# A change to a kernel

A Trainium2 kernel in Tile. Each change is traced through the code before it is run; then its result is given, and at the end why.

## The inputs

From the reference program:

~~~python
D_MODEL = 1024
BATCH = 1
SEQ = 512
DEPTH = 2
N_MIXERS = 2
N_SSD_LAYERS = (DEPTH + 1) // 2
N_HGRN_LAYERS = DEPTH // 2
SSD_EXPAND = 2
SSD_D_INNER = SSD_EXPAND * D_MODEL
SSD_HEAD_DIM = 64
SSD_N_HEADS = SSD_D_INNER // SSD_HEAD_DIM
SSD_N_GROUPS = 4
SSD_HEADS_PER_GROUP = SSD_N_HEADS // SSD_N_GROUPS
SSD_D_STATE = 128
SSD_CONV_WIDTH = 4
SSD_CHUNK = 128
SSD_BC_DIM = SSD_N_GROUPS * SSD_D_STATE
SSD_CONV_DIM = SSD_D_INNER + 2 * SSD_BC_DIM
SSD_IN_DIM = SSD_D_INNER + SSD_CONV_DIM + SSD_N_HEADS
HGRN_EXPAND = 128
HGRN_N_HEADS = D_MODEL // HGRN_EXPAND
HGRN_HEAD_V = D_MODEL // HGRN_N_HEADS
HGRN_CHUNK = 64
HGRN_IN_DIM = 4 * D_MODEL
D_FF = 4 * D_MODEL
PLE_DIM = 256
DEEPNORM_ALPHA = (2.0 * DEPTH) ** 0.25
DEEPNORM_BETA = (8.0 * DEPTH) ** -0.25
LN_EPS = 1e-5
RMS_EPS = 1e-5
kernel_name = "hybrid_ssd_hgrn2_deepnorm_trunk"
~~~

The reference program's inputs, by name, type and shape:

~~~text
x: float32 [1, 512, 1024]
p: float32 [2, 1, 512, 256]
ssd_w_in: float32 [1, 1024, 5152]
ssd_conv_w: float32 [1, 4, 3072]
ssd_conv_b: float32 [1, 3072]
ssd_dt_bias: float32 [1, 32]
ssd_a_log: float32 [1, 32]
ssd_d: float32 [1, 32]
ssd_norm_w: float32 [1, 2048]
ssd_w_out: float32 [1, 2048, 1024]
hgrn_w_in: float32 [1, 1024, 4096]
hgrn_lower_bounds: float32 [1, 1024]
hgrn_norm_w: float32 [1, 128]
hgrn_w_out: float32 [1, 1024, 1024]
ln_g: float32 [2, 2, 1024]
ln_b: float32 [2, 2, 1024]
mlp_w1: float32 [2, 1024, 4096]
mlp_w2: float32 [2, 4096, 1024]
ple_w_proj: float32 [2, 256, 1024]
ple_w_gate: float32 [2, 1024, 1024]
~~~

## The kernel

This version passes the check below. Parts that the changes do not touch are left out, as marked.

~~~python
from contextlib import ExitStack
import numpy as np
import concourse.bass as bass
from concourse import mybir
from concourse._compat import with_exitstack
F32 = mybir.dt.float32
F32R = mybir.dt.float32r
U8 = mybir.dt.uint8
AF = mybir.ActivationFunctionType
ALU = mybir.AluOpType
PSUM = bass.MemoryType.PSUM
P = 128
T = 512
NCH = 4
D = 1024
DI = 2048
NG = 4
FF = 4096
PLE = 256
ALPHA = 4.0 ** 0.25
EPS = 1e-5
LEAD = 100
RAWS = 3
FIRST = 1000
SOON = 40
EARLY = 60
PERIODS = ("TTTTTTTT",) + 3 * ("TTQTQTQTQTQTQTQ",) + ("QQQQQQQ",)
SUMS = (60, 300, 300, 300)
JOBS = "q2 q3 v2 q4 q5 q6 q7 v3 o".split()
FILL = (2.94, 1.15, 1.35, 1.95, 2.22)
VALUE_SUMS = 60
STEPS = (2.0, 2.0, 1.4, 1.33)
AHEAD = 6.0
READY = 4
LAST = 0.78
CONSTS = dict(ident=P, triu=P, eps=1, convw=96, convb=24, dskip=16, snw=16, dtc=2, hlb=8, hnw=1)
@with_exitstack
def trunk(ctx: ExitStack, tc, a):
    nc = tc.nc
    pool = lambda name, bufs, **kw: ctx.enter_context(tc.tile_pool(name=name, bufs=bufs, **kw))
    cpool = pool("consts", 1)
    raws = pool("raws", RAWS)
# ... lines 43 to 49 left out
    psj = pool("psj", 4, space=PSUM)
# ... lines 51 to 54 left out
    def nm(s):
        uid[0] += 1
        return f"{s}_{uid[0]}"
    def mk(p, shape, tag, dt=F32, **kw):
        return p.tile(list(shape), dt, tag=tag, name=nm(tag), **kw)
    def f32(t):
        return t.bitcast(F32)
    two = dict(xs=2, sz=2, cv=2, cm=2, cbm=2)
    mlp = dict(r=8, blk=2, sg=2)
    bufs = dict(ssd=dict(two, ss=2), mlp0=mlp, hgrn=dict(two, xs=4, sz=4, cv=4, y=2, pv=2, btok=2, sc=2, scb=2, qd=2), mlp1=mlp)
    phase = []
    def begin(name):
        if phase:
            phase[1].__exit__(None, None, None)
            phase.clear()
        phase.append(tc.tile_pool(name=name, bufs=1, reuse_waits="tile"))
        phase.append(phase[0].__enter__())
        phase.reverse()
        phase.append(bufs[name])
    def tmp(tag, shape, dt=F32):
        return mk(phase[0], shape, tag, dt, bufs=phase[2].get(tag, 1))
    def bank(p, tag):
        return mk(p, [P, T], tag)
    def bc(ap, axis, n):
        v = ap.unsqueeze(axis)
        shape = list(v.shape)
        shape[axis] = n
        return v.to_broadcast(shape)
    def unit(src, lead=LEAD):
        n = src.shape[1]
        with tc.high_priority(offset=lead):
            raw = mk(raws, [P, 1024], "raw")
            nc.sync.dma_start(raw[:, :n], src)
        return split(raw[:, :n], lead)
    def split(f, lead=LEAD):
        n = f.shape[1]
        with tc.high_priority(offset=lead):
            hi = mk(whip, [P, 1024], "whi", F32R)
            nc.scalar.copy(hi[:, :n], f)
            lo = mk(wlop, [P, 1024], "wlo", F32R)
            nc.vector.tensor_sub(lo[:, :n], f, f32(hi[:, :n]))
        return hi, lo
    def mm3(out, sh, sl, mh, ml, start, stop, **kw):
        nc.tensor.matmul(out, sh, mh, start=start, stop=False, **kw)
        nc.tensor.matmul(out, sh, ml, start=False, stop=False, **kw)
        nc.tensor.matmul(out, sl, mh, start=False, stop=stop, **kw)
    class Split:
        def __init__(self, n):
            self.hi = [mk(b8, [P, 4, T], "b8", F32R) for _ in range((n + 3) // 4)]
            self.lo = [mk(b8, [P, 4, T], "b8", F32R) for _ in range((n + 3) // 4)]
        def h(self, k, sl=slice(0, T)):
            return self.hi[k // 4][:, k % 4, sl]
        def l(self, k, sl=slice(0, T)):
            return self.lo[k // 4][:, k % 4, sl]
    def project(src, xs, ps, m=P, tok=slice(0, T)):
        hi, lo = src
        for k in range(8):
            c = slice(k * m, (k + 1) * m)
            mm3(ps[:m, tok], hi[:, c], lo[:, c], xs.h(k, tok), xs.l(k, tok), k == 0, k == 7)
# ... lines 114 to 119 left out
        ps = bank(psm, "pm")
# ... lines 121 to 125 left out
        slots = [acc[:, k, :].rearrange("p (a t) -> p a t", a=2) for k in range(4)]
# ... lines 127 to 142 left out
    cols, at = {}, 0
# ... lines 144 to 156 left out
    def ln_params(i):
        g = mk(w4, [P, D], "a")
        b = mk(w4, [P, D], "b")
        nc.sync.dma_start(g, a["ln"][2 * i : 2 * i + 1, :].to_broadcast([P, D]))
        nc.sync.dma_start(b, a["ln"][2 * i + 1 : 2 * i + 2, :].to_broadcast([P, D]))
        return g, b
    def layer_norm(i, c, gb, sums=None):
# ... lines 164 to 166 left out
        if sums is None:
# ... lines 168 to 170 left out
            nc.vector.bn_aggr(mv, st.rearrange("p a b -> p (a b)"))
            nc.scalar.activation(sd, mv[:, 1:2], AF.Sqrt, bias=eps)
        else:
            nc.vector.tensor_scalar(mv[:, 0:1], sums[:, c, 0:1], sums[:, c, 1:2], -1.0 / D, ALU.add, ALU.mult)
            sq = mk(sm, [P, 2], "lnsq")
            for h in range(2):
                nc.scalar.activation(
                    tmp("cbm" if i == 2 else "sg", [P, T]), src[:, h * 512 : (h + 1) * 512], AF.Square, bias=mv[:, 0:1], accum_out=sq[:, h : h + 1]
                )
            nc.vector.tensor_add(mv[:, 1:2], sq[:, 0:1], sq[:, 1:2])
            nc.scalar.activation(sd, mv[:, 1:2], AF.Sqrt, scale=1.0 / D, bias=eps)
        rs = mk(sm, [P, 1], "lnrs")
        nc.vector.reciprocal(rs, sd)
# ... lines 184 to 186 left out
    def transpose_split(src, dst, c):
        sl = slice(c * P, (c + 1) * P)
        for q in range(2):
# ... lines 190 to 198 left out
            yield
    def out_part(units, n, xs, c, h, first, scale, last=False, sums=None):
        sl = slice(c * P, (c + 1) * P)
        ps = bank(psj, "pj")
# ... lines 203 to 207 left out
        with tc.high_priority(offset=SOON if last else 0):
            if scale is not None:
                nc.vector.scalar_tensor_tensor(d, ps, scale[:, c : c + 1], d, ALU.mult, ALU.add)
            elif first:
                nc.vector.scalar_tensor_tensor(d, d, ALPHA, ps, ALU.mult, ALU.add)
            elif sums is not None:
                nc.vector.tensor_tensor_reduce(d, ps, d, 1.0, 0.0, ALU.add, ALU.add, sums[:, c, h : h + 1])
            else:
                nc.vector.tensor_add(d, ps, d)
    def out_project(w, xs, first, after=None, turned=None, sums=None, scale=None):
        if after is not None:
            units = [unit(w[i]) for i in range(4)]
            for c in range(NCH):
                for h in range(2):
                    out_part(units[2 * h : 2 * h + 2], 4, xs, c, h, first, scale, True, sums)
                after(c)
                for _ in turned(c):
                    pass
        else:
            for h in range(2):
                units = [unit(w[2 * h + i]) for i in range(2)]
                for c in range(NCH):
                    out_part(units, 4, xs, c, h, first, scale)
    def norm(i):
        gb = ln_params(i)
        h_s = Split(8)
        sums = mk(sm, [P, NCH, 2], "lnsum") if i else None
        def chunk(c):
            with tc.high_priority(offset=SOON if c < 2 or i % 2 == 0 else 0):
                layer_norm(i, c, gb, sums)
        return h_s, chunk, lambda c: transpose_split(acc[:, c, :], h_s, c), sums
# ... lines 239 to 241 left out
        def put(name, f):
            hi, lo = blk[name][:, 0, ks, :], blk[name][:, 1, ks, :]
            nc.scalar.copy(hi, f)
            nc.vector.tensor_sub(lo, f, f32(hi))
# ... lines 246 to 258 left out
        def load(i, u, src):
            t[i][u] = tmp("r", [P, 1024])
            nc.sync.dma_start(t[i][u], src)
# ... lines 262 to 273 left out
    def block_product(w, blk, lead, first, after=None, turns=None, sums=None):
# ... lines 275 to 277 left out
        def product(x, f, name, start, i, j, turns=None):
# ... lines 279 to 282 left out
            for c in range(2):
                ps = banks[name][c]
                sl = slice(c * P, (c + 1) * P)
                for k in range(4):
# ... lines 287 to 290 left out
                    if turns and (c, k) in ((0, 3), (1, 1)):
                        next(turns)
                d = acc[:, 2 - 2 * i + c, j * 512 : (j + 1) * 512]
                with tc.high_priority(offset=SOON if after else 0):
# ... lines 295 to 317 left out
    def mlp_and_gate(layer, h_s, last):
        w1, w2 = a[f"w1_{layer}"], a[f"w2_{layer}"]
        blocks = {}
        def hidden(g):
# ... lines 322 to 326 left out
            for p in range(2):
                tiles = [4 * (2 * g + r) + 2 * p + i for r in range(2) for i in range(2)]
                us = []
                if g == p == 0:
                    for m in tiles:
                        us.append((unit(w1[m]), bank(psj, "pj")))
                        project(us[-1][0], h_s, us[-1][1], tok=slice(0, 256))
                zs = []
                for r in range(2):
                    z = mk(w4, [P, 2, T], "ab"[r])
                    for i in range(2):
# ... lines 338 to 344 left out
                        if i == 1:
                            nc.scalar.activation(z, z, AF.Square)
                            zs.append(z)
                            if r == 1:
                                half_blocks(blocks[g], *zs, p)
                        yield
        for g, period in enumerate(PERIODS):
            if g < 4:
                tiles = hidden(g)
            if g > 0:
# ... lines 355 to 362 left out
                w = [[[w2[8 * g - 8 + 4 * i + 2 * j + u] for u in range(2)] for j in range(2)] for i in range(2)]
                products = block_product(w, blocks.pop(g - 1), SUMS[g - 1], g == 1, *((after, turned(0), sums) if g == 4 else ()))
            for op in period:
                next(tiles if op == "T" else products)
        x_n = None if last else Split(8)
        rows = None if last else [tmp("blk", [P, 2, 4, 256]) for _ in range(2)]
        late = []
        def turn(h, c):
            sl = slice(c * P, (c + 1) * P)
            pt = bank(pst, "pt")
            for j in range(4):
                nc.tensor.transpose(pt[:, j * P : (j + 1) * P], acc[:, c, h * 512 + j * P : h * 512 + (j + 1) * P], ident)
            v = pt.rearrange("p (j t) -> p j t", j=4)
            hh = x_n.hi[h][:, :, sl]
            nc.scalar.copy(hh, v)
            nc.scalar.copy(rows[c // 2][:, h, :, c % 2 * P : (c % 2 + 1) * P], v)
            nc.vector.tensor_sub(x_n.lo[h][:, :, sl], v, f32(hh))
        pps = {}
        def proj(c, pu, chunk=None, cs=slice(0, T)):
            ps = pps[c] = bank(*((psj, "pj") if c > 1 and pps else (psy, "py%d" % (c % 2))))
            sl = slice(c * P, (c + 1) * P) if chunk is None else slice(chunk * P, (chunk + 1) * P)
            for k in range(2):
                ks = slice(k * 512 + cs.start, k * 512 + cs.stop)
                mm3(ps[:, cs], p_s[0][:, k, sl], p_s[1][:, k, sl], pu[0][:, ks], pu[1][:, ks], k == 0, k == 1)
        for h in range(2):
            pu = unit(a[f"wp_{layer}"][h])
            gu = [unit(a[f"wg_{layer}"][4 * h + j]) for j in range(4)]
            for c in range(NCH):
                sl = slice(c * P, (c + 1) * P)
                if h == c == 0:
                    turns = turned(1)
                    for i in range(NCH):
                        proj(i, pu)
                        if i in (1, 2):
                            next(turns)
                end = last and h == 1 and c == NCH - 1
                if h == 1 and not end:
# ... lines 400 to 403 left out
                for k in range(8):
                    ks = slice((k % 2) * 512, (k % 2 + 1) * 512)
                    mm3(pg, h_s.h(k, sl), h_s.l(k, sl), gu[k // 2][0][:, ks], gu[k // 2][1][:, ks], k == 0, k == 7)
                    if turns and k in (2, 5):
                        next(turns)
                nc.scalar.activation(sg, pg, AF.Sigmoid)
                for i in range(2 if end else 1):
                    n = 256 if end else 512
                    cs = slice(i * n, (i + 1) * n)
                    if end:
                        proj(i, pu, c, cs)
                    pp = pps.pop(i if end else c)[:, cs]
                    nc.vector.tensor_mul(sg[:, cs], pp, sg[:, cs])
                    fs = slice(h * 512 + i * n, h * 512 + (i + 1) * n)
                    d = acc[:, c, fs]
                    nc.vector.tensor_add(d, sg[:, cs], d)
                    if last:
                        nc.sync.dma_start(a["out"][c * P : (c + 1) * P, fs], d)
                while late:
                    late.pop(0)()
                if not last:
                    late.append(lambda h=h, c=c: turn(h, c))
        return x_n, rows, late
    def values4(xs, rows, late):
        w = [[[a["whvg"][4 * j + 2 * i + u] for u in range(2)] for j in range(2)] for i in range(2)]
        t1, t2, t3, t4 = weight_sums(w, VALUE_SUMS, nc.vector)
        a11, a12, a21, a22 = (rows[i][:, j] for i in range(2) for j in range(2))
        res = [[mk(w4, [P, 2, T], "ab"[i]) for i in range(2)] for _ in range(2)]
        def put(f):
            t = mk(b8, [P, 2, 4, 256], "b8", F32R)
            nc.scalar.copy(t[:, 0], f)
            nc.vector.tensor_sub(t[:, 1], f, f32(t[:, 0]))
            return lambda k, c: tuple(t[:, i, k, c * P : (c + 1) * P] for i in range(2))
        def part(i, j):
            sl = lambda c: slice((2 * i + c) * P, (2 * i + c + 1) * P)
            return lambda k, c: (xs.h(4 * j + k, sl(c)), xs.l(4 * j + k, sl(c)))
        def product(x, us, banks, start, drain):
            for c in range(2):
                for k in range(4):
                    hi, lo = us[k // 2]
                    ks = slice(k % 2 * T, (k % 2 + 1) * T)
                    mm3(banks[c], *x(k, c), hi[:, ks], lo[:, ks], start and k == 0, k == 3, skip_group_check=True)
                with tc.high_priority(offset=SOON):
                    drain(c, banks[c])
        def first(i, j):
            return lambda c, ps: nc.scalar.copy(res[j][i][:, c], ps)
        def more(i, j):
            return lambda c, ps: nc.vector.tensor_add(res[j][i][:, c], ps, res[j][i][:, c])
        pair = lambda: [bank(psj, "pj") for _ in range(2)]
        sums = lambda t: [split(v) for v in t]
# ... lines 454 to 472 left out
        for j in range(2):
            for i in range(2):
                g = res[j][i][:, :, 256:]
                nc.scalar.activation(g, g, AF.Silu)
            made["vg", j] = res[j]
    ps = bank(psj, "pj")
    first = [bank(psy, "py0"), bank(psy, "py1"), bank(psj, "pj"), bank(psj, "pj")]
# ... lines 480 to 501 left out
    ab = row("xs")
    nc.scalar.activation(ab, pre, AF.Abs, bias=dtb)
    nc.scalar.activation(ab, ab, AF.Exp, scale=-1.0)
    vb = row("sz")
    nc.vector.tensor_scalar(vb, pre, dtb, 0.0, ALU.add, ALU.max)
    up = row("cv")
    nc.vector.tensor_scalar_add(up, ab, 1.0)
    r1 = row("cbm")
# ... lines 510 to 524 left out
    for c in range(NCH):
        nc.sync.dma_start(csd[:, c * P : (c + 1) * P], cs[32 * c : 32 * c + 32])
    wt = row("sz")
    nc.scalar.activation(wt, cs, AF.Exp, scale=-1.0, bias=cs[:, P - 1 : P])
    nc.vector.tensor_mul(wt, wt, dt)
    def dt_tail():
        pt = bank(pst, "pt")
        for i, src in enumerate((dt, cs, wt)):
            nc.tensor.transpose(pt[:, i * P : (i + 1) * P], src, ident)
        t = mk(cpool, [P, 3, NCH, 32], "toks")
        nc.vector.tensor_copy(t, pt[:, : 3 * P].rearrange("p (i c h) -> p i c h", i=3, c=NCH))
        return t[:, 0], t[:, 2], t[:, 1]
    def conv_silu(ps, i, out):
        cv = tmp("cv", [P, T])
        nc.scalar.activation(cv, ps, AF.Identity, scale=convw[:, i, 3:4], bias=convb[:, i : i + 1])
        for k in range(3):
            d = 3 - k
            nc.vector.scalar_tensor_tensor(cv[:, d:], ps[:, : T - d], convw[:, i, k : k + 1], cv[:, d:], ALU.mult, ALU.add)
        nc.scalar.activation(out, cv, AF.Silu)
    wssd = a["wssd"]
    def projected(i):
        if i < 4:
            return first[i]
        ps = bank(psj, "pj")
        project(unit(wssd[i - 4]), x_s, ps)
        return ps
    def bc_group(g):
        bcm = []
        for which in range(2):
            ps = projected(10 * g + which)
            t = tmp(("bm", "cm")[which], [P, T])
            conv_silu(ps, 16 + 4 * which + g, t)
            bcm.append(t)
        return bcm
    def bc_prep(bcm):
# ... lines 560 to 575 left out
    def xz(j):
        ps = projected(10 * (j // 4) + 2 + 2 * (j % 4))
        xs = tmp("xs", [P, T])
        conv_silu(ps, j, xs)
        if j == 1:
            toks.extend(dt_tail())
        ps = projected(10 * (j // 4) + 3 + 2 * (j % 4))
        sz = tmp("sz", [P, T])
        nc.scalar.activation(sz, ps, AF.Silu)
        return xs, sz
    def core(j, xs, sz, y, toks, btok, cbm, cm, ss=None):
        dt_tok, w_tok, cs_tok = toks
        csb = mk(w4, [P, 2, T], "a")
        nc.sync.dma_start(csb, bass.AP(tensor=csd.tensor, offset=csd.offset + 2 * j * T, ap=[[0, P], [T, 2], [1, T]]))
        pt = bank(pst, "pt")
        for c in range(NCH):
            nc.tensor.transpose(pt[:, c * P : (c + 1) * P], xs[:, c * P : (c + 1) * P], ident)
        xdt = tmp("xdt", [P, 8, 64])
        v = pt.rearrange("p (c h q) -> p (c h) q", c=NCH, h=2)
        xdt4 = xdt.rearrange("p (c h) q -> p c h q", c=NCH)
        hs = slice(2 * j, 2 * j + 2)
        ptv = pt.rearrange("p (c h q) -> p c h q", c=NCH, h=2)
        xw = tmp("xw", [P, 3, 2, 64])
        nc.vector.tensor_mul(xw, ptv[:, 0:3], bc(w_tok[:, 0:3, hs], 3, 64))
        nc.vector.tensor_mul(xdt4, ptv, bc(dt_tok[:, :, hs], 3, 64))
        pst_ = bank(psm, "pm")
        for c in range(3):
            nc.tensor.matmul(
                pst_[:, c * P : (c + 1) * P], btok[:, c, :], xw[:, c].rearrange("p h q -> p (h q)"), start=True, stop=True
            )
        cd = mk(sm, [P, 2, NCH], "cd")
        nc.scalar.activation(cd, csb.rearrange("p h (c l) -> p h c l", c=NCH)[:, :, :, P - 1], AF.Exp)
        pv = tmp("pv", [P, 3, 2, 64])
        stv = pst_[:, : 3 * P].rearrange("p (c h q) -> p c h q", c=3, h=2)
        nc.vector.tensor_copy(pv[:, 0], stv[:, 0])
        for c in range(1, 3):
            nc.vector.tensor_mul(pv[:, c], pv[:, c - 1], bc(cd[:, :, c], 2, 64))
            nc.vector.tensor_add(pv[:, c], stv[:, c], pv[:, c])
        m = mk(w4, [P, 2, T], "b")
        for r in range(2):
            for c in range(NCH):
                sl = slice(c * P, (c + 1) * P)
                nc.vector.tensor_scalar(
                    m[:, r, sl], csb[:, r, sl], cs_tok[:, c, 2 * j + r : 2 * j + r + 1], 0.0, ALU.subtract, ALU.min
                )
        nc.scalar.activation(m, m, AF.Exp)
        nc.vector.tensor_mul(m, m, bc(cbm, 1, 2))
        ecs = tmp("ecs", [P, 3 * P])
        for r in range(2):
            rs = slice(64 * r, 64 * r + 64)
            nc.scalar.activation(ecs[rs], csb[rs, r, P:], AF.Exp)
        yd = bank(psy, "py0")
        for c in range(NCH):
            sl = slice(c * P, (c + 1) * P)
            for r in range(2):
                nc.tensor.matmul(
                    yd[64 * r : 64 * r + 64, sl], xdt[:, 2 * c + r, :], m[:, r, sl], start=True, stop=True
                )
        ri = None if ss is None else rms_group(ss)
        yo = bank(psy, "py1")
        for c in range(1, NCH):
            nc.tensor.matmul(
                yo[:, c * P : (c + 1) * P],
                pv[:, c - 1].rearrange("p h q -> p (h q)"),
                cm[:, c * P : (c + 1) * P],
                start=True,
                stop=True,
            )
        nc.vector.scalar_tensor_tensor(y, xs, dskip[:, j : j + 1], yd, ALU.mult, ALU.add)
        nc.vector.tensor_mul(ecs, yo[:, P:], ecs)
        nc.vector.tensor_add(y[:, P:], y[:, P:], ecs)
        nc.vector.tensor_mul(y, y, sz)
        return ri
    def sq_sum(y, ss):
        sq = tmp("ss" if ss is None else "sq", [P, T])
        nc.scalar.activation(sq, y, AF.Square)
        if ss is None:
            return sq
        nc.vector.tensor_add(ss, ss, sq)
        return ss
    def rms_group(ss):
        pr = bank(pst, "pt")
        for c in range(NCH):
            for r in range(0, P, 64):
                nc.tensor.matmul(
                    pr[r : r + 64, 64 * c : 64 * c + 64], ss[:, c * P + r : c * P + r + 64], ones_s, start=True, stop=True
                )
        ri = mk(sm, [P, NCH], "ri")
        nc.scalar.activation(ri, pr[:, : 64 * NCH].rearrange("p (c n) -> p c n", c=NCH)[:, :, 0], AF.Sqrt, bias=eps)
        nc.vector.reciprocal(ri, ri)
        return ri
    def ssd_out(g, s, ri, *after):
        out_project(a["wso"][4 * g : 4 * g + 4], s, False, *after, scale=ri)
    pend = None
    ys = None
    bcm = None
    prep = None
    outs = []
    for j in range(17):
        nbcm = bc_group(j // 4) if j % 4 == 0 and j < 16 else None
        cur = xz(j) if j < 16 else None
        if j == 4:
            nc.sync.dma_start(acc, a["x"])
            for c in range(NCH):
                nc.vector.tensor_scalar(acc[:, c, :], acc[:, c, :], ALPHA, None, ALU.mult)
        if pend is not None:
            i = j - 1
            if i % 4 == 0:
                ys = Split(4)
                ss = None
                prep = bc_prep(bcm)
            y = tmp("y", [P, T])
            due = bool(outs) and (i % 4 == 1 or i == 15) and i != 13
            ri = core(i, *pend, y, toks, *prep, outs[0][2] if due else None)
            w = snw[:, i : i + 1]
            nc.scalar.activation(ys.h(i % 4), y, AF.Copy, scale=w)
            nc.vector.scalar_tensor_tensor(ys.l(i % 4), y, w, f32(ys.h(i % 4)), ALU.mult, ALU.subtract)
            ss = sq_sum(y, ss)
            if i % 4 == 3:
                outs.append((i // 4, ys, ss))
            if due:
                ssd_out(*outs.pop(0)[:2], ri)
        if nbcm is not None:
            bcm = nbcm
        pend = cur
    h_s, *after = norm(0)
    g, s, ss = outs.pop(0)
    ssd_out(g, s, rms_group(ss), *after)
    begin("mlp0")
    x_s, rows, late = mlp_and_gate(0, h_s, False)
    made = {}
    with tc.manual_schedule(engines={mybir.EngineType.PE}):
        values4(x_s, rows, late)
    begin("hgrn")
    lmask = mk(cpool, [P, 8, 32], "lmask", U8)
    lmf = mk(raws, [P, 1024], "raw")[:, :256].rearrange("p (m l) -> p m l", m=8)
    nc.sync.dma_start(lmf, a["lmask"])
    nc.vector.tensor_copy(lmask, lmf)
    scs = [tmp("sc", [P, NCH, P]) for _ in range(2)]
    scbs = [tmp("scb", [P, NCH, 32]) for _ in range(2)]
    for t in scs + scbs:
        nc.gpsimd.memset(t, 0.0)
    lb0 = mk(cpool, [P, 8], "lb0")
    nc.vector.tensor_sub(lb0, hlb, hlb)
    nc.scalar.activation(lb0, lb0, AF.Exp)
    lbr = mk(cpool, [P, 8], "lbr")
    nc.vector.reciprocal(lbr, lb0)
    nc.vector.tensor_mul(lb0, lb0, lbr)
    lb = mk(cpool, [P, 8], "lb")
    nc.vector.tensor_sub(lb, lb0, lb0)
    lbc = mk(cpool, [P, 8], "lbc")
    nc.vector.tensor_scalar(lbc, lb, -1.0, 1.0, ALU.mult, ALU.add)
    sources = []
    raised, ready = [], []
    def lift():
        if sources:
            raw = mk(raws, [P, 1024], "raw")
            with tc.high_priority(offset=LEAD):
                nc.sync.dma_start(raw, sources.pop(0))
            raised.append(raw)
    def feed(n=1):
        while n and raised and len(ready) < READY:
            ready.append(split(raised.pop(0), 0))
            lift()
            n -= 1
    def take():
        if not ready:
            feed()
        return ready.pop(0)
    def vg(i):
        pss = {}
        units = []
        res = [mk(w4, [P, 2, T], "ab"[half]) for half in range(2)]
        for j, c in ((j, c) for j in range(4) for c in range(NCH)):
            if j == len(units):
                units.append(take())
            if j == 0:
                pss[c] = bank(psj, "pj")
            hi, lo = units[j]
            sl = slice(c * P, (c + 1) * P)
            for k in range(2):
                ks = slice(k * 512, (k + 1) * 512)
                x = x_s.h(2 * j + k, sl), x_s.l(2 * j + k, sl)
                mm3(pss[c], *x, hi[:, ks], lo[:, ks], j + k == 0, j == 3 and k == 1)
                yield 0.65
            if j == 3:
                nc.scalar.copy(res[c // 2][:, c % 2], pss[c])
        for r in res:
            nc.scalar.activation(r[:, :, 256:], r[:, :, 256:], AF.Silu)
        made["vg", i] = res
    def qf(h):
        ps = []
        for w in range(2):
            hi, lo = take()
            ps.append(bank(psj, "pj"))
            for k in range(8):
                c = slice(k * P, (k + 1) * P)
                mm3(ps[w], hi[:, c], lo[:, c], x_s.h(k), x_s.l(k), k == 0, k == 7)
                yield 0.65
            if w == 0:
                q = tmp("xs", [P, T])
                nc.scalar.copy(q, ps[0])
        f = tmp("sz", [P, T])
        nc.scalar.activation(f, ps[1], AF.Sigmoid)
        nc.scalar.activation(f, f, AF.Identity, scale=lbc[:, h : h + 1], bias=lb[:, h : h + 1])
        kk = tmp("cv", [P, T])
        nc.scalar.activation(kk, ps[1], AF.Sigmoid, scale=-1.0)
        nc.scalar.activation(kk, kk, AF.Copy, scale=lbc[:, h : h + 1])
        made["qf", h] = q, f, kk
    def out0():
        for h in range(2):
            units = [take() for i in range(2)]
            for c in range(NCH):
                sl = slice(c * P, (c + 1) * P)
                ps = bank(psj, "pj")
                for k in range(4):
                    hi, lo = units[k // 2]
                    ks = slice((k % 2) * 512, (k % 2 + 1) * 512)
                    mm3(ps, halves[0].h(k, sl), halves[0].l(k, sl), hi[:, ks], lo[:, ks], k == 0, k == 3)
                    yield 0.65
                d = acc[:, c, h * 512 : (h + 1) * 512]
                nc.vector.scalar_tensor_tensor(d, d, ALPHA, ps, ALU.mult, ALU.add)
    for job in ["q0", "q1"] + JOBS:
        name, n = {"v": ("whvg", 4), "q": ("whq", 2), "o": ("who", 4)}[job[0]]
        sources += [a[name][n * int(job[1:] or 0) + j] for j in range(n)]
    def background():
        yield from qf(0)
        yield from qf(1)
        for job in JOBS:
            yield from {"v": vg, "q": qf}[job[0]](int(job[1])) if job != "o" else out0()
    bg = background()
    credit = [0.0]
    def need(*key):
        while key not in made:
            next(bg)
        return made[key]
    def fill(n):
        credit[0] += n
        while credit[0] > 0:
            n = next(bg, None)
            if n is None:
                return
            credit[0] -= n
    def blocks32(t):
        return t.rearrange("p (b u) -> p b u", u=32)
    def distant(near, qd, tot, u):
        sv = qd.rearrange("p k (s f u) -> p k s f u", f=4, u=u)
        tv = tot.rearrange("p (k s f) -> p k s f", k=T // 32, f=4)
        v2 = near[:, :, 64:80].rearrange("p k (s t u) -> p k s t u", t=2, u=u)
        v3 = near[:, :, 80:].rearrange("p k (s u) -> p k s u", u=u)
        for t in range(2):
            nc.vector.tensor_mul(v2[:, :, :, t], sv[:, :, :, 2 + t], bc(tv[:, :, :, 1 + t], 3, u))
        nc.vector.tensor_mul(v3, v2[:, :, :, 1], bc(tv[:, :, :, 1], 3, u))
    def enter_heads(h0):
        R = range(2)
        q, f, kk = ([need("qf", h0 + r)[n] for r in R] for n in range(3))
        near = [tmp("qd", [P, T // 32, 88]) for r in R]
        qd = [t[:, :, 32:64] for t in near]
        for r in R:
            nc.vector.tensor_mul(qd[r], blocks32(q[r]), blocks32(f[r]))
            distant(near[r], qd[r], f[r], 1)
        for r in R:
            nc.scalar.copy(near[r][:, :, :32], blocks32(q[r]))
        made["core", h0] = q, f, kk, near, qd
    def hcore(h0, s, i0):
        R = range(2)
        q, f, kk, near, qd = made.pop(("core", h0))
        py = lambda r: bank(psy, "py%d" % r)
        tokens = lambda c, b: (slice(b, b + 32), slice(c * P + b, c * P + b + 32))
        tot = f
        tots = [tmp("y", [P, T]) for r in R]
        toff = 0
        wide = {0: 0, 2: 32}
        keep = lambda to, mask, pc: nc.vector.copy_predicated(to, bc(mask, 1, NCH), pc)
        byblock = lambda t: t.rearrange("p (c b u) -> p c b u", c=NCH, u=32)
        for m in range(5):
            half = 1 << m
            if m in wide:
                pcs = [py(r) for r in R]
            for r in R:
                if m not in wide and m < 4:
                    continue
                n = 88 - wide[m] if m in wide else 16
                for c in range(NCH):
                    for b in range(0, P, 32):
                        bs, ts = tokens(c, b)
                        if m in wide:
                            at, qs = n * c, near[r][:, ts.start // 32, wide[m] :]
                        else:
                            at, qs = 224 + n * c, qd[r][:, ts.start + 16 : ts.stop]
                        nc.tensor.matmul(pcs[r][bs, at : at + n], kk[r][:, ts], qs, start=True, stop=True)
            nb = T // (2 * half)
            nt = []
            for r in R:
                kv = kk[r].rearrange("p (b two u) -> p b two u", two=2, u=half)
                tv = tot[r].rearrange("p (b two) -> p b two", two=2)
                nc.vector.tensor_mul(kv[:, :, 0, :], kv[:, :, 0, :], bc(tv[:, :, 1], 2, half))
                if m < 4:
                    old = qd[r].rearrange("p k (s two u) -> p k s two u", two=2, u=half)
                    new = old if m < 3 else q[r].rearrange("p (k s two u) -> p k s two u", k=T // 32, two=2, u=half)
                    ta = tot[r].rearrange("p (k s two) -> p k s two", k=T // 32, two=2)[:, :, :, 0]
                    nc.vector.tensor_mul(new[:, :, :, 1], old[:, :, :, 1], bc(ta, 3, half))
                    if m == 3:
                        nc.scalar.copy(new[:, :, :, 0], old[:, :, :, 0])
                        qd[r] = q[r]
                else:
                    qv = qd[r].rearrange("p (b two u) -> p b two u", two=2, u=half)
                    nc.vector.tensor_mul(qv[:, :, 1, :], qv[:, :, 1, :], bc(tv[:, :, 0], 2, half))
                nt.append(tots[r][:, toff : toff + nb])
                nc.vector.tensor_mul(nt[r], tv[:, :, 0], tv[:, :, 1])
            toff += nb
            tot = nt
            if m == 4:
                far = [t.rearrange("p k l -> p (k l)")[:, : 96 * NCH].rearrange("p (c d u) -> p c d u", c=NCH, u=32) for t in near]
                for r in R:
                    qv, tv = byblock(qd[r]), tot[r].rearrange("p (c b) -> p c b", c=NCH)
                    nc.vector.tensor_mul(far[r][:, :, :2], qv[:, :, 2:], bc(tv[:, :, 1:3], 3, 32))
                    nc.vector.tensor_mul(far[r][:, :, 2], far[r][:, :, 1], bc(tv[:, :, 1], 2, 32))
            if m == 1:
                for r in R:
                    distant(near[r], qd[r], tot[r], 4)
            for r in R if m not in wide else ():
                sc, scb, pc = scs[r], scbs[r], pcs[r]
                if m < 4:
                    w = m - 1
                    n = 88 - wide[w]
                    u = 1 << w
                    pc = pc[:, : n * NCH].rearrange("p (c l) -> p c l", c=NCH)
                    if w == 0:
                        keep(scb, lmask[:, 0], pc[:, :, :32])
                    pc = pc[:, :, 32 - wide[w] :]
                    m0 = 1 + 3 * (w // 2)
                    keep(scb, lmask[:, m0], pc[:, :, :32])
                    sv = scb.rearrange("p c (s f u) -> p c s f u", f=4, u=u)
                    mv = lmask.rearrange("p m (s f u) -> p m s f u", f=4, u=u)
                    v2 = pc[:, :, 32:48].rearrange("p c (s t u) -> p c s t u", t=2, u=u)
                    for t in range(2):
                        keep(sv[:, :, :, 2 + t], mv[:, m0 + 1, :, 2 + t], v2[:, :, :, t])
                    keep(sv[:, :, :, 3], mv[:, m0 + 2, :, 3], pc[:, :, 48:].rearrange("p c (s u) -> p c s u", u=u))
                elif m == 4:
                    pc = pc[:, 224:288].rearrange("p (c l) -> p c l", c=NCH)
                    keep(scb[:, :, 16:], lmask[:, 7, 16:], pc)
                    for b in range(0, P, 32):
                        bs = slice(b, b + 32)
                        nc.scalar.copy(sc[bs, :, bs], scb[bs])
            if m not in wide:
                feed()
                yield FILL[0] * STEPS[m // 2]
        row = lambda k, odd: 32 * (3 - k if odd else k)
        first = lambda k: 288 + 128 * (k == 2)
        runs = [[(0, 0), (0, 2)], [(1, 0), (1, 2), (2, 1), (2, 3)], [(2, 0), (2, 2), (1, 1), (1, 3)], [(0, 1), (0, 3)]]
        runs = [[(k, c, b) for k, c in run for b in range(k + 1, 4)] for run in runs]
        for r in R:
            qv = byblock(qd[r])
            for group in zip(*runs):
                for k, c, b in group:
                    g, at, s0 = row(k, c % 2), first(k) + 32 * ((3 - k) * (c // 2) + b - k - 1), c * P + 32 * k
                    qs = qv[:, c, b] if b == k + 1 else far[r][:, c, 2 if k == 0 and b == 3 else b - 2]
                    nc.tensor.matmul(pcs[r][g : g + 32, at : at + 32], kk[r][:, s0 : s0 + 32], qs, start=True, stop=True)
        nt = []
        for r in R:
            kv, tv = byblock(kk[r]), tot[r].rearrange("p (c b) -> p c b", c=NCH)
            wv = tots[r][:, toff : toff + 2 * NCH].rearrange("p (c b) -> p c b", c=NCH)
            nt.append(tots[r][:, toff + 2 * NCH : toff + 3 * NCH])
            nc.vector.tensor_mul(wv[:, :, 1], tv[:, :, 2], tv[:, :, 3])
            nc.vector.tensor_mul(wv[:, :, 0], tv[:, :, 1], wv[:, :, 1])
            nc.vector.tensor_mul(kv[:, :, :2], kv[:, :, :2], bc(wv, 3, 32))
            nc.vector.tensor_mul(kv[:, :, 2], kv[:, :, 2], bc(tv[:, :, 3], 2, 32))
            nc.vector.tensor_mul(nt[r], tv[:, :, 0], wv[:, :, 0])
        heads = [t.rearrange("p (c b) -> p c b", c=NCH)[:, :, 0] for t in tot]
        tot = nt
        def settle(r):
            qv = byblock(qd[r])
            nc.vector.tensor_mul(qv[:, :, 1], qv[:, :, 1], bc(heads[r], 2, 32))
            nc.vector.tensor_mul(qv[:, :, 2:], far[r][:, :, 0::2], bc(bc(heads[r], 2, 2), 3, 32))
            for k in range(3):
                for odd in range(2):
                    g, n = row(k, odd), 96 - 32 * k
                    pc = pcs[r][g : g + 32, first(k) : first(k) + 2 * n].rearrange("p (c l) -> p c l", c=2)
                    nc.scalar.copy(scs[r][32 * k : 32 * k + 32, odd::2, 32 * (k + 1) :], pc)
        yield FILL[0] * STEPS[3]
        kt = []
        for r in R:
            pt = bank(pst, "pt")
            for c in range(3):
                nc.tensor.transpose(pt[:, c * P : (c + 1) * P], kk[r][:, c * P : (c + 1) * P], ident)
            kt.append(tmp("btok", [P, 3, P]))
            nc.scalar.copy(kt[r], pt[:, : 3 * P].rearrange("p (c k) -> p c k", c=3))
            settle(1 - r)
            if r:
                feed()
            yield FILL[1]
        res = need("vg", h0 // 2)
        v = lambda c, r: res[c // 2][:, c % 2, r * P : (r + 1) * P]
        sg = lambda c, r: res[c // 2][:, c % 2, 256 + r * P : 256 + (r + 1) * P]
        sv = []
        for r in R:
            pss = py(1) if r else bank(psm, "pm")
            for c in range(3):
                nc.tensor.matmul(pss[:, c * P : (c + 1) * P], kt[r][:, c, :], v(c, r), start=True, stop=True)
            sv.append(tmp("pv", [P, 3, P]))
            nc.scalar.copy(sv[r][:, 0], pss[:, 0:P])
            for c in range(1, 3):
                nc.vector.scalar_tensor_tensor(
                    sv[r][:, c], sv[r][:, c - 1], tot[r][:, c : c + 1], pss[:, c * P : (c + 1) * P], ALU.mult, ALU.add
                )
            yield FILL[2]
        if h0 < 6:
            enter_heads(h0 + 2)
        feed()
        os = []
        for r in R:
            po = py(r)
            for c in range(NCH):
                sl = slice(c * P, (c + 1) * P)
                nc.tensor.matmul(po[:, sl], scs[r][:, c, :], v(c, r), start=True, stop=c == 0)
                if c:
                    nc.tensor.matmul(po[:, sl], qd[r][:, sl], sv[r][:, c - 1, :], start=False, stop=True)
            ms = mk(sm, [P, NCH], "hms")
            o = tmp("cbm", [P, NCH, P])
            for c in range(NCH):
                nc.scalar.activation(o[:, c, :], po[:, c * P : (c + 1) * P], AF.Square, accum_out=ms[:, c : c + 1])
            nc.scalar.activation(ms, ms, AF.Sqrt, scale=1.0 / P, bias=eps)
            ri = mk(sm, [P, NCH], "hri")
            nc.vector.reciprocal(ri, ms)
            for c in range(NCH):
                nc.vector.scalar_tensor_tensor(
                    o[:, c, :], po[:, c * P : (c + 1) * P], ri[:, c : c + 1], sg(c, r), ALU.mult, ALU.mult
                )
            os.append(o)
            yield FILL[3]
        for r in R:
            pt = bank(pst, "pt")
            for c in range(NCH):
                nc.tensor.transpose(pt[:, c * P : (c + 1) * P], os[r][:, c, :], ident)
            nc.scalar.activation(s.h(i0 + r), pt, AF.Copy, scale=hnw[:, 0:1])
            nc.vector.scalar_tensor_tensor(s.l(i0 + r), pt, hnw[:, 0:1], f32(s.h(i0 + r)), ALU.mult, ALU.subtract)
            feed()
            yield FILL[4]
    halves = []
    with tc.manual_schedule(engines={mybir.EngineType.PE, mybir.EngineType.Activation, mybir.EngineType.DVE}):
        for _ in range(RAWS):
            lift()
        feed(3)
        for h in range(0, 8, 2):
            if h % 4 == 0:
                halves.append(Split(4))
            if h == 0:
                enter_heads(0)
                fill(AHEAD)
            scale = 1.0 if h < 6 else LAST
            for n in hcore(h, halves[-1], h % 4):
                fill(n * scale)
        for _ in bg:
            pass
    h_s, *after = norm(2)
    out_project(a["who"][4:8], halves[1], False, *after)
    begin("mlp1")
    mlp_and_gate(1, h_s, True)
    phase[1].__exit__(None, None, None)
def _levels():
    i = np.arange(P)
    out = np.zeros((P, 8, 32), np.float32)
    s, l = i[:, None] % 32, i[None, :32]
    out[:, 0, :] = s == l
    for n, u in ((1, 1), (4, 4)):
        for d in range(3):
            out[:, n + d, :] = (s // u == l // u - d - 1) & (s // (4 * u) == l // (4 * u))
    out[:, 7, :] = (s < 16) & (l >= 16)
    return out
def _tiles_m(w):
    k, m = w.shape
    return np.ascontiguousarray(w.reshape(k // P, P, m // P, P).transpose(2, 1, 0, 3)).reshape(m // P, P, k)
def _tiles_g(w):
    k = w.shape[0]
    v = w.reshape(k // 512, 2, 2, P, 2, 512).transpose(0, 4, 1, 3, 2, 5)
    return np.ascontiguousarray(v).reshape(k // 128, P, D)
def _tiles_h(w):
    k = w.shape[0]
    v = w.reshape(k // 256, 2, P, 2, 512).transpose(3, 0, 2, 1, 4)
    return np.ascontiguousarray(v).reshape(k // 128, P, D)
def _tiles_vg(wv, wg):
    v = np.stack([wv, wg]).reshape(2, 4, 2, P, 4, 256).transpose(4, 1, 3, 2, 0, 5)
    return np.ascontiguousarray(v).reshape(16, P, 1024)
def _cols(v):
    return np.ascontiguousarray(v.reshape(-1, P).T)
def _rows(v):
    return np.ascontiguousarray(v.reshape(-1, P, v.shape[1]).transpose(1, 0, 2))
def kernel(**inputs):
    import concourse.bacc as _bacc
    import concourse.tile as _tile
    from concourse.bass_utils import run_bass_kernel_spmd as _run
    g = {k: np.asarray(v) for k, v in inputs.items()}
    f = np.float32
    x = g["x"][0]
    w = g["ssd_w_in"][0]
    wz, wx, wbc, wdt = w[:, :DI], w[:, DI : 2 * DI], w[:, 2 * DI : 2 * DI + D], w[:, 2 * DI + D :]
    tz, tx, tbc = _tiles_m(wz), _tiles_m(wx), _tiles_m(wbc)
    order = []
    for i in range(4):
        order += [tbc[i], tbc[4 + i]]
        for j in range(4 * i, 4 * i + 4):
            order += [tx[j], tz[j]]
    early = np.stack([t.reshape(P, 8, P) for t in order[:4]], axis=2).reshape(P, 8, T)
    wh = g["hgrn_w_in"][0]
    hq, hf, hv, hg = (wh[:, i * D : (i + 1) * D] for i in range(4))
    tq, tf = _tiles_m(hq), _tiles_m(hf)
    cw = g["ssd_conv_w"][0]
    dtc = np.tile(np.stack([g["ssd_dt_bias"][0], g["ssd_a_log"][0]], axis=1), (4, 1))
    consts = {
        "ident": np.eye(P, dtype=f),
        "triu": np.triu(np.ones((P, P), f)),
        "eps": np.full((P, 1), EPS, f),
        "convw": np.ascontiguousarray(cw.T.reshape(24, P, 4).transpose(1, 0, 2)).reshape(P, 96),
        "convb": _cols(g["ssd_conv_b"][0]),
        "dskip": _cols(np.repeat(g["ssd_d"][0], 64)),
        "snw": _cols(g["ssd_norm_w"][0]),
        "dtc": dtc,
        "hlb": _cols(g["hgrn_lower_bounds"][0]),
        "hnw": g["hgrn_norm_w"][0].reshape(P, 1),
    }
    lng, lnb = g["ln_g"].reshape(4, D), g["ln_b"].reshape(4, D)
    arrays = {
        "x": np.ascontiguousarray(x.reshape(NCH, P, D).transpose(1, 0, 2)),
        "xw": np.ascontiguousarray(np.stack([_rows(x.T), early], axis=2).transpose(1, 0, 2, 3)),
        "wdt": np.ascontiguousarray(wdt.reshape(8, P, 32).transpose(1, 0, 2)).reshape(P, 256),
        "wssd": np.stack(order[4:]),
        "wso": _tiles_g(g["ssd_w_out"][0]),
        "whq": np.stack([t[h] for h in range(8) for t in (tq, tf)]),
        "whvg": _tiles_vg(hv, hg),
        "who": _tiles_g(g["hgrn_w_out"][0]),
        "cst": np.concatenate([consts[n] for n in CONSTS], axis=1),
        "lmask": _levels(),
        "ln": np.stack([v[i] for i in range(4) for v in (lng, lnb)]),
    }
    for i in range(2):
        arrays[f"w1_{i}"] = _tiles_m(g["mlp_w1"][i])
        arrays[f"w2_{i}"] = _tiles_g(g["mlp_w2"][i])
        arrays[f"wp_{i}"] = _tiles_h(g["ple_w_proj"][i])
        arrays[f"wg_{i}"] = _tiles_h(g["ple_w_gate"][i])
        arrays[f"pT_{i}"] = _rows(g["p"][i, 0].T)
    nc = _bacc.Bacc("TRN2", target_bir_lowering=False, num_devices=1, dynamic_dma_scratch_size=1024)
    feeds, args = {}, {}
    for name, v in arrays.items():
        v = np.ascontiguousarray(v)
        feeds[f"in_{name}"] = v
        args[name] = nc.dram_tensor(f"in_{name}", v.shape, mybir.dt.from_np(v.dtype), kind="ExternalInput").ap()
    args["csd"] = nc.dram_tensor("csd", (32, T), F32).ap()
    args["out"] = nc.dram_tensor("out_0", (T, D), F32, kind="ExternalOutput").ap()
    with _tile.TileContext(nc) as tc:
        trunk(tc, args)
    r = _run(nc, [feeds], core_ids=[0])
    return r.results[0]["out_0"].reshape(1, T, D)
~~~

## The check

Each version is built for the chip and then run in the instruction-level simulator with its race detector on. The run must end, and the outputs must be finite and agree with the reference within bounds. A version can fail by a data race, a semaphore race, a deadlock, NaN or inf, wrong values, a read of memory that it has not written, or a refusal by the build. The simulator fills memory that was never written with NaN and refuses most reads of bytes that still belong to an earlier tile. Tile gives a tile its slot at its first write; tiles of one tag take their slots in the order in which the code first writes them, while other ready work may be reordered; a deadlock over slots is found when the kernel is built. The race detector takes semaphore waits and drains, with what follows from them, as order. Queue order serves between TensorE's matmuls and transposes, except in the row-tile case below; on another engine it does not order a compute instruction's write after an earlier compute instruction's read, whatever the distance. It also counts as data races, when nothing orders them, two engines on one PSUM bank and 32-partition quadrant, reads included; two matmuls from different row tiles of one tiling mode into one bank and quadrant; and two Pool instructions in which different Q7 cores both read or both write the same 16 partitions, the cores being counted from each operand's start partition. A wait on an engine's compute instruction covers its earlier compute instructions. Most reads of SBUF or PSUM bytes last written under another tensor's name are refused, padding included.

## Change 1, to the kernel above

~~~diff
--- before.py
+++ after.py
@@ -733,6 +733,10 @@
             with tc.high_priority(offset=LEAD):
                 nc.sync.dma_start(raw, sources.pop(0))
             raised.append(raw)
+    due = []
+    def flush():
+        while due:
+            due.pop(0)()
     def feed(n=1):
         while n and raised and len(ready) < READY:
             ready.append(split(raised.pop(0), 0))
@@ -760,10 +764,13 @@
                 yield 0.65
             if j == 3:
                 nc.scalar.copy(res[c // 2][:, c % 2], pss[c])
-        for r in res:
-            nc.scalar.activation(r[:, :, 256:], r[:, :, 256:], AF.Silu)
-        made["vg", i] = res
+        def finish():
+            for r in res:
+                nc.scalar.activation(r[:, :, 256:], r[:, :, 256:], AF.Silu)
+            made["vg", i] = res
+        due.append(finish)
     def qf(h):
+        flush()
         ps = []
         for w in range(2):
             hi, lo = take()
@@ -775,13 +782,15 @@
             if w == 0:
                 q = tmp("xs", [P, T])
                 nc.scalar.copy(q, ps[0])
-        f = tmp("sz", [P, T])
-        nc.scalar.activation(f, ps[1], AF.Sigmoid)
-        nc.scalar.activation(f, f, AF.Identity, scale=lbc[:, h : h + 1], bias=lb[:, h : h + 1])
-        kk = tmp("cv", [P, T])
-        nc.scalar.activation(kk, ps[1], AF.Sigmoid, scale=-1.0)
-        nc.scalar.activation(kk, kk, AF.Copy, scale=lbc[:, h : h + 1])
-        made["qf", h] = q, f, kk
+        def finish():
+            f = tmp("sz", [P, T])
+            nc.scalar.activation(f, ps[1], AF.Sigmoid)
+            nc.scalar.activation(f, f, AF.Identity, scale=lbc[:, h : h + 1], bias=lb[:, h : h + 1])
+            kk = tmp("cv", [P, T])
+            nc.scalar.activation(kk, ps[1], AF.Sigmoid, scale=-1.0)
+            nc.scalar.activation(kk, kk, AF.Copy, scale=lbc[:, h : h + 1])
+            made["qf", h] = q, f, kk
+        due.append(finish)
     def out0():
         for h in range(2):
             units = [take() for i in range(2)]
@@ -807,7 +816,10 @@
     credit = [0.0]
     def need(*key):
         while key not in made:
-            next(bg)
+            if due:
+                flush()
+            else:
+                next(bg)
         return made[key]
     def fill(n):
         credit[0] += n
@@ -919,6 +931,7 @@
                         bs = slice(b, b + 32)
                         nc.scalar.copy(sc[bs, :, bs], scb[bs])
             if m not in wide:
+                flush()
                 feed()
                 yield FILL[0] * STEPS[m // 2]
         row = lambda k, odd: 32 * (3 - k if odd else k)
@@ -953,6 +966,7 @@
                     g, n = row(k, odd), 96 - 32 * k
                     pc = pcs[r][g : g + 32, first(k) : first(k) + 2 * n].rearrange("p (c l) -> p c l", c=2)
                     nc.scalar.copy(scs[r][32 * k : 32 * k + 32, odd::2, 32 * (k + 1) :], pc)
+        feed()
         yield FILL[0] * STEPS[3]
         kt = []
         for r in R:
@@ -962,8 +976,6 @@
             kt.append(tmp("btok", [P, 3, P]))
             nc.scalar.copy(kt[r], pt[:, : 3 * P].rearrange("p (c k) -> p c k", c=3))
             settle(1 - r)
-            if r:
-                feed()
             yield FILL[1]
         res = need("vg", h0 // 2)
         v = lambda c, r: res[c // 2][:, c % 2, r * P : (r + 1) * P]
@@ -1010,6 +1022,8 @@
                 nc.tensor.transpose(pt[:, c * P : (c + 1) * P], os[r][:, c, :], ident)
             nc.scalar.activation(s.h(i0 + r), pt, AF.Copy, scale=hnw[:, 0:1])
             nc.vector.scalar_tensor_tensor(s.l(i0 + r), pt, hnw[:, 0:1], f32(s.h(i0 + r)), ALU.mult, ALU.subtract)
+            if r:
+                flush()
             feed()
             yield FILL[4]
     halves = []
@@ -1028,6 +1042,7 @@
                 fill(n * scale)
         for _ in bg:
             pass
+        flush()
     h_s, *after = norm(2)
     out_project(a["who"][4:8], halves[1], False, *after)
     begin("mlp1")
~~~

### Trace

1. The diff, hunk by hunk.
- Hunk 1: a list `due` and a function `flush()` that calls and empties it.
- Hunk 2, `vg`: the Silu on the two `res` tiles (pool `w4`) and `made["vg", i]` move into `finish`, which is appended to `due`. `qf` calls `flush()` first.
- Hunk 3, `qf`: both Sigmoid reads of `ps[1]` (pool `psj`, tag "pj"), the "sz" and "cv" tiles and `made["qf", h]` move into `finish`.
- Hunk 4: `need` flushes if `due` is non-empty, otherwise advances `bg`.
- Hunk 5: `flush()` before the yields at m = 1, 3, 4 in `hcore`.
- Hunks 6 and 7: one `feed()` moves from after the kk transposes to before the `STEPS[3]` yield.
- Hunk 8: `flush()` at r = 1 of the last loop.
- Hunk 9: `flush()` after `bg` is drained.

2. Names and closures. Each call of `qf` or `vg` makes its own `ps`, `h`, `res` and `i`, and `due.append(finish)` is the last statement, so `finish` sees final values. `due` is also a bool in the earlier SSD loop (`due = bool(outs) and ...`). The new `due = []` comes after that loop, and no printed later line expects the bool. This closes.

3. Does `need` terminate? With `due` empty it advances `bg`. When a job ends, its finish is appended and the next job starts in the same `next`. For `need("qf", 0)`, the 17th `next` ends qf(0) and enters qf(1), whose first line flushes. `need` finds the key. No Python loop hangs.

4. PSUM slots. `psj = pool("psj", 4, space=PSUM)` gives tag "pj" four banks. Before the change, `ps[1]` of `qf` had its last reader emitted as the job ended. Now the reader is emitted at the next flush, so the bank stays occupied until then. `vg` with j = 0 takes `pss[c] = bank(psj, "pj")` for c = 0..3, and all four stay open until j = 3. Together with a pending `ps[1]`, that is five banks against four. `vg` does not flush at its start. The question is whether a flush always falls between the end of the preceding `qf` and the fourth bank of `vg`.

5. Number the `next(bg)` calls by the yield they reach. A `qf` has 2 x 8 = 16 yields, and a `vg` has 4 x 4 x 2 = 32.
- q0: 1-16, q1: 17-32, q2: 33-48, q3: 49-64, v2: 65-96, q4: 97-112.
- q5: 113-128, q6: 129-144, q7: 145-160, v3: 161-192, o: 193-224.
Call 65 appends q3's finish and writes v2's bank 0. Banks 1 and 2 are first written in calls 67 and 69, and bank 3 in call 71. So a flush is needed after call 65 and before call 71.

6. Run h = 0. `enter_heads(0)` needs qf 0 (calls 1-17) and qf 1 (calls 18-33; call 33 starts qf(2), which flushes q1). Then `fill(AHEAD)` with 6.0 makes ceil(6.0 / 0.65) = 10 calls, reaching 43. The total of calls after 33 stays at the ceiling of accumulated credit over 0.65, since `credit` is carried.
- m = 1: flush, yield 2.94 x 2.0 = 5.88; total 11.88, 19 calls, at 52. Call 49 enters qf(3) and flushes q2.
- m = 3: flush, yield 5.88; total 17.76, 28 calls, at 61.
- m = 4: flush with nothing pending, yield 2.94 x 1.4 = 4.116; total 21.876, 33.66 rounds to 34, at 67. Call 65 has appended q3's finish; v2 banks 0 and 1 are written.
- After the head-distance matmuls: `feed()` only, no flush, then yield 2.94 x 1.33 = 3.910; total 25.786, 39.67 rounds to 40, at 73.
This last fill contains call 71, the first write of v2's bank 3, while q3's finish is still in `due`.

7. Who holds the four slots at call 71? v2 banks 0, 1 and 2 are open: their copies `nc.scalar.copy(res[c // 2][:, c % 2], pss[c])` come only at j = 3, calls 89 and later. The fourth is q3's `ps[1]`, whose Sigmoid readers have not been emitted. q3's `ps[0]` was freed by `nc.scalar.copy(q, ps[0])`, and that slot is among the three used. The matmul of call 71 therefore needs q3's finish to run.

8. Where does that finish land? After call 73, r = 0 of the transpose loop emits PE transposes of `kk[0]` into "pt", then `nc.scalar.copy(kt[r], pt...)`, then a yield without flush; r = 1 does the same. `need("vg", 0)` comes next. `values4` shows `made["vg", j] = res[j]` for j = 0, 1, so the key is there and the loop body with its flush is not entered. The state products follow, with `nc.scalar.copy(sv[r][:, 0], pss[:, 0:P])`. Only then does `enter_heads(2)` ask for ("qf", 3), find it missing and flush.

9. Could Activation simply run the finish early? The section stands under `tc.manual_schedule(engines={PE, Activation, DVE})`, taken as keeping each named engine in code order. Activation must first pass `nc.scalar.copy(kt[0], pt...)`, which reads transposes placed on PE after call 71. Those transposes wait behind call 71's matmul; that matmul waits for q3's `ps[1]` slot; the slot waits for the Sigmoids, which stand behind the kt copy. The cycle is closed. It needs no timing coincidence: the counts come from Python arithmetic, and call 71 lies between 67 and 73, well clear of rounding.

10. The same pattern around v3 (calls 161-167) may or may not meet a flush; it is later, so its count is not needed. `out0` after v3 is milder, since v3's finish reads only `res` and holds no bank.

11. Remaining places. The moved `feed()` still pops only from `raised`, and `take()` feeds when `ready` is empty. The final `flush()` finds nothing that out0 needs. In `hcore(4)` and `hcore(6)` the vg results go through `need`, which flushes the Silu before `sg` is used, so no unfinished value is read. The "sz" and "cv" tags have four slots in `hgrn`. No unordered access or illegal operand appears: the deferred instructions keep their engine and operands.

12. Weighing. The values would be right if the program ran, and no race is seen. The bank count at call 71 is certain under code order. The remaining doubt is whether `manual_schedule` lets Activation pull the Sigmoids ahead of the kt copy. The forecast is a slot deadlock over "pj" during the first head pair, found at build.

Verdict before the run: it deadlocks (chance of passing: 6 in 100).

### Result

The version deadlocked.

~~~text
DeadlockException: Deadlock detected!
Tile pj_1207_7267 (needed by I-7268, InstMatmult from kernel.py::98) is waiting for a slot of tag 'pj' of pool 'psj' (bufs=4); all of that tag's slots are held by pj_1195_7097, pj_1201_7182, pj_1202_7189, pj_1206_7260.
Tile raw_1218_7346 (needed by I-7347, InstDMACopy from kernel.py::734) is waiting for a slot of tag 'raw' of pool 'raws' (bufs=3); all of that tag's slots are held by raw_1193_7081, raw_1198_7169, raw_1205_7255.
If the tiles on a line above must be live at the same time, raise bufs= for their tag or give some of them another tag.
  line 1140, in kernel: with _tile.TileContext(nc) as tc:
~~~

## Trying a fix

Steps 5 to 9 found it: pj_1207_7267 is v2's bank 3, pj_1195_7097 is q3's `ps[1]`, and pj_1201, pj_1202 and pj_1206 are v2's open banks. raw_1218 follows from the stalled splits. `vg` must flush before its fourth bank, whatever the fill counts.

~~~diff
--- before.py
+++ after.py
@@ -755,4 +755,6 @@
                 units.append(take())
             if j == 0:
+                if c == 3:
+                    flush()
                 pss[c] = bank(psj, "pj")
             hi, lo = units[j]
~~~

At v2's fourth bank the Sigmoids now precede the matmul of call 71, and their own inputs precede them, so the cycle opens. The new "sz" and "cv" tiles are the fourth of four slots. At v3 the flush at m = 4 already comes before call 167, so the guard adds nothing there. Left-out buffer counts for `w4` and the splits remain the risk, but their order of use barely changes. Chance of passing: 90 in 100.

The patched version passed the check.

The pass confirms that `flush()` before `pss[3]` frees the slot; the patched version was not run on a chip. It cures the fault and gives up only part of q3's deferral. That `vg` itself must flush is too strong: by the counts, a flush before `yield FILL[0] * STEPS[3]` would also come in time, though not independently of them. The left-out counts of `w4` and the splits were named only as a risk.

## Why change 1 failed

The rule: when all of a tag's slots are held, the first write of its next tile waits for the last use of a tile that holds one; where each engine is kept in code order, that last use must not stand behind work that waits for that write. The four slots are in the printed `psj` line; that `manual_schedule` keeps code order is inferred from its name and fits the message. In the passing kernel the Sigmoids were emitted when `qf` ended, before v2's first bank.

On a chip. The build stops while the instructions are being ordered, so no program exists and nothing reaches a chip.

The trace in hindsight. Steps 6 to 9 decided it, and their counts hold. The message's uids agree: 1196 to 1198 are the m = 4 feed, 1199 and 1200 `res`, 1203 to 1205 the feed before `STEPS[3]`. Step 9 took `manual_schedule` to keep Activation in code order; the result supports it. Step 5 was too strict in asking for a flush before call 71: by step 9's reading, one emitted after call 71 but before the first kt copy would leave Activation free to run the Sigmoids. Step 8 used the printed end of `values4`. Step 10 left the v3 case open: by recount, call 161 falls in the fill after m = 3, so the flush at m = 4 comes before call 167, and in the patched version the flush at `c == 3` finds nothing pending there. The trace did not foresee the raw line: `take()` in call 81 needs the slot of raw_1193, whose split is emitted after the kt copies.

To carry over. When the last reader of a PSUM bank is deferred to a later flush in hand-ordered code, count open banks of its tag against `bufs` at every first write between the job's end and the next flush, and check whether that flush stands behind work queued after the blocked matmul.
